# A change to a kernel

A Trainium2 kernel in Tile. Each change is traced through the code before it is run; then its result is given, and at the end why.

## The reference

~~~python
import math
import jax, jax.numpy as jnp
from jax import lax
import numpy as np
D_MODEL = 1024
BATCH = 1
SEQ = 256
DEPTH = 2
N_MIXERS = 2
N_SSD_LAYERS = (DEPTH + 1) // 2
N_SC_LAYERS = DEPTH // 2
RMS_EPS = 1e-5
D_FF = 2816
SSD_EXPAND = 2
SSD_D_INNER = SSD_EXPAND * D_MODEL
SSD_HEAD_DIM = 64
SSD_N_HEADS = SSD_D_INNER // SSD_HEAD_DIM
SSD_N_GROUPS = 4
SSD_HEADS_PER_GROUP = SSD_N_HEADS // SSD_N_GROUPS
SSD_D_STATE = 128
SSD_CONV_W = 4
SSD_CHUNK = 128
SSD_CONV_DIM = SSD_D_INNER + 2 * SSD_N_GROUPS * SSD_D_STATE
SSD_IN_DIM = SSD_D_INNER + SSD_CONV_DIM + SSD_N_HEADS
SSD_DT_MIN = 1e-3
SSD_DT_MAX = 1e-1
SC_CONV_W = 3
kernel_name = "hybrid_ssd_shortconv_macaron"
def rmsnorm(x, w):
    xf = x.astype(jnp.float32)
    inv = lax.rsqrt(jnp.mean(xf * xf, axis=-1, keepdims=True) + RMS_EPS)
    return (xf * inv).astype(x.dtype) * w
def swiglu(h, w_gate, w_up, w_down):
    return (jax.nn.silu(h @ w_gate) * (h @ w_up)) @ w_down
def causal_dwconv(u, w):
    k_w = w.shape[0]
    s = u.shape[1]
    upad = jnp.pad(u, ((0, 0), (k_w - 1, 0), (0, 0)))
    out = upad[:, 0:s] * w[0]
    for k in range(1, k_w):
        out = out + upad[:, k:k + s] * w[k]
    return out
def causal_decay(a_cs):
    t = a_cs.shape[-1]
    seg = a_cs[..., :, None] - a_cs[..., None, :]
    mask = jnp.tril(jnp.ones((t, t), dtype=bool))
    return jnp.exp(jnp.where(mask, seg, -jnp.inf))
def ssd_chunked(x, dt, a, bm, cm):
    b, s = x.shape[0], x.shape[1]
    nc = s // SSD_CHUNK
    G, E, P, L = SSD_N_GROUPS, SSD_HEADS_PER_GROUP, SSD_HEAD_DIM, SSD_CHUNK
    x_dt = x.astype(jnp.float32) * dt[..., None]
    xc = x_dt.reshape(b, nc, L, G, E, P)
    ac = (dt * a).reshape(b, nc, L, G, E).transpose(0, 3, 4, 1, 2)
    bc = bm.astype(jnp.float32).reshape(b, nc, L, G, SSD_D_STATE)
    cc = cm.astype(jnp.float32).reshape(b, nc, L, G, SSD_D_STATE)
    a_cs = jnp.cumsum(ac, axis=-1)
    lmat = causal_decay(a_cs)
    cb = jnp.einsum("bclgn,bcsgn->bgcls", cc, bc)
    y_diag = jnp.einsum("bgcls,bgecls,bcsgep->bclgep", cb, lmat, xc)
    decay_states = jnp.exp(a_cs[..., -1:] - a_cs)
    states = jnp.einsum("bclgn,bgecl,bclgep->bcgepn", bc, decay_states, xc)
    states = jnp.concatenate([jnp.zeros_like(states[:, :1]), states], axis=1)
    chunk_tot = jnp.pad(a_cs[..., -1], ((0, 0), (0, 0), (0, 0), (1, 0)))
    decay_chunk = causal_decay(jnp.cumsum(chunk_tot, axis=-1))
    new_states = jnp.einsum("bgezc,bcgepn->bzgepn", decay_chunk, states)
    prev_states = new_states[:, :-1]
    y_off = jnp.einsum("bclgn,bcgepn,bgecl->bclgep", cc, prev_states, jnp.exp(a_cs))
    return (y_diag + y_off).reshape(b, s, SSD_N_HEADS, P)
def ssd_mixer(h, w_in, conv_w, conv_b, dt_bias, a_log, d_skip, norm_w, w_out):
    b, s, _ = h.shape
    zxbcdt = h @ w_in
    z = zxbcdt[..., :SSD_D_INNER]
    xbc = zxbcdt[..., SSD_D_INNER:SSD_D_INNER + SSD_CONV_DIM]
    dt_raw = zxbcdt[..., SSD_D_INNER + SSD_CONV_DIM:]
    xbc = jax.nn.silu(causal_dwconv(xbc, conv_w) + conv_b)
    gn = SSD_N_GROUPS * SSD_D_STATE
    xs = xbc[..., :SSD_D_INNER].reshape(b, s, SSD_N_HEADS, SSD_HEAD_DIM)
    bm = xbc[..., SSD_D_INNER:SSD_D_INNER + gn].reshape(b, s, SSD_N_GROUPS, SSD_D_STATE)
    cm = xbc[..., SSD_D_INNER + gn:].reshape(b, s, SSD_N_GROUPS, SSD_D_STATE)
    dt = jax.nn.softplus(dt_raw.astype(jnp.float32) + dt_bias.astype(jnp.float32))
    a = -jnp.exp(a_log.astype(jnp.float32))
    y = ssd_chunked(xs, dt, a, bm, cm)
    y = y + xs.astype(jnp.float32) * d_skip.astype(jnp.float32)[:, None]
    y = y.reshape(b, s, SSD_D_INNER)
    g = y * jax.nn.silu(z.astype(jnp.float32))
    gg = g.reshape(b, s, SSD_N_GROUPS, SSD_D_INNER // SSD_N_GROUPS)
    gg = gg * lax.rsqrt(jnp.mean(gg * gg, axis=-1, keepdims=True) + RMS_EPS)
    g = gg.reshape(b, s, SSD_D_INNER).astype(h.dtype) * norm_w
    return g @ w_out
def shortconv_mixer(h, w_in, conv_w, w_out):
    bcu = h @ w_in
    bg = bcu[..., :D_MODEL]
    cg = bcu[..., D_MODEL:2 * D_MODEL]
    u = bcu[..., 2 * D_MODEL:]
    v = causal_dwconv(cg * u, conv_w)
    return (bg * v) @ w_out
def setup_inputs(seed: int = 0) -> dict:
    key = jax.random.key(seed)
    ks = jax.random.split(key, 20)
    f32 = jnp.float32
    nrm = lambda k, shape, fan_in: jax.random.normal(k, shape, f32) * (fan_in ** -0.5)
    x = jax.random.normal(ks[0], (BATCH, SEQ, D_MODEL), f32)
    norm_w = 1.0 + 0.01 * jax.random.normal(ks[1], (DEPTH, 3, D_MODEL), f32)
    ffn_w_gate = nrm(ks[2], (DEPTH, 2, D_MODEL, D_FF), D_MODEL)
    ffn_w_up = nrm(ks[3], (DEPTH, 2, D_MODEL, D_FF), D_MODEL)
    ffn_w_down = nrm(ks[4], (DEPTH, 2, D_FF, D_MODEL), D_FF)
    ssd_w_in = nrm(ks[5], (N_SSD_LAYERS, D_MODEL, SSD_IN_DIM), D_MODEL)
    ssd_conv_w = nrm(ks[6], (N_SSD_LAYERS, SSD_CONV_W, SSD_CONV_DIM), SSD_CONV_W)
    ssd_conv_b = 0.01 * jax.random.normal(ks[7], (N_SSD_LAYERS, SSD_CONV_DIM), f32)
    dt0 = jnp.exp(jax.random.uniform(ks[8], (N_SSD_LAYERS, SSD_N_HEADS), f32)
                  * (math.log(SSD_DT_MAX) - math.log(SSD_DT_MIN)) + math.log(SSD_DT_MIN))
    ssd_dt_bias = dt0 + jnp.log(-jnp.expm1(-dt0))
    ssd_a_log = jnp.log(jax.random.uniform(ks[9], (N_SSD_LAYERS, SSD_N_HEADS), f32, 1.0, 16.0))
    ssd_d = 1.0 + 0.1 * jax.random.normal(ks[10], (N_SSD_LAYERS, SSD_N_HEADS), f32)
    ssd_norm_w = 1.0 + 0.01 * jax.random.normal(ks[11], (N_SSD_LAYERS, SSD_D_INNER), f32)
    ssd_w_out = nrm(ks[12], (N_SSD_LAYERS, SSD_D_INNER, D_MODEL), SSD_D_INNER)
    sc_w_in = nrm(ks[13], (N_SC_LAYERS, D_MODEL, 3 * D_MODEL), D_MODEL)
    sc_conv_w = nrm(ks[14], (N_SC_LAYERS, SC_CONV_W, D_MODEL), SC_CONV_W)
    sc_w_out = nrm(ks[15], (N_SC_LAYERS, D_MODEL, D_MODEL), D_MODEL)
    final_norm_w = 1.0 + 0.01 * jax.random.normal(ks[16], (D_MODEL,), f32)
    return {"x": x, "norm_w": norm_w, "ffn_w_gate": ffn_w_gate, "ffn_w_up": ffn_w_up,
            "ffn_w_down": ffn_w_down, "ssd_w_in": ssd_w_in, "ssd_conv_w": ssd_conv_w,
            "ssd_conv_b": ssd_conv_b, "ssd_dt_bias": ssd_dt_bias, "ssd_a_log": ssd_a_log,
            "ssd_d": ssd_d, "ssd_norm_w": ssd_norm_w, "ssd_w_out": ssd_w_out,
            "sc_w_in": sc_w_in, "sc_conv_w": sc_conv_w, "sc_w_out": sc_w_out,
            "final_norm_w": final_norm_w}
def reference(x, norm_w, ffn_w_gate, ffn_w_up, ffn_w_down, ssd_w_in, ssd_conv_w, ssd_conv_b,
              ssd_dt_bias, ssd_a_log, ssd_d, ssd_norm_w, ssd_w_out, sc_w_in, sc_conv_w,
              sc_w_out, final_norm_w):
    for i in range(DEPTH):
        x = x + 0.5 * swiglu(rmsnorm(x, norm_w[i, 0]), ffn_w_gate[i, 0], ffn_w_up[i, 0], ffn_w_down[i, 0])
        h = rmsnorm(x, norm_w[i, 1])
        j = i // N_MIXERS
        if i % N_MIXERS == 0:
            mix = ssd_mixer(h, ssd_w_in[j], ssd_conv_w[j], ssd_conv_b[j], ssd_dt_bias[j],
                            ssd_a_log[j], ssd_d[j], ssd_norm_w[j], ssd_w_out[j])
        else:
            mix = shortconv_mixer(h, sc_w_in[j], sc_conv_w[j], sc_w_out[j])
        x = x + mix
        x = x + 0.5 * swiglu(rmsnorm(x, norm_w[i, 2]), ffn_w_gate[i, 1], ffn_w_up[i, 1], ffn_w_down[i, 1])
    return rmsnorm(x, final_norm_w)
_drawn_inputs = setup_inputs
def setup_inputs(seed=0):
    import zlib
    import numpy as np
    out = dict(_drawn_inputs(seed))
    spreads = {}
    factors = {'norm_w': 2.96,
     'ssd_conv_b': 4.222,
     'ssd_norm_w': 21.238,
     'final_norm_w': 32.724,
     'ssd_d': 8.0}
    for name, (base, spread) in spreads.items():
        noise = np.random.default_rng([zlib.crc32(name.encode()), seed]).standard_normal(out[name].shape)
        drawn = base * np.exp(spread * noise) if base else spread * noise
        out[name] = __import__('jax').numpy.asarray(drawn.astype(out[name].dtype))
    for name, factor in factors.items():
        out[name] = (out[name] * factor).astype(out[name].dtype)
    return out
~~~

## The kernel

This version passes the check below.

~~~python
from contextlib import ExitStack
import numpy as np
import concourse.bacc as bacc
import concourse.bass as bass
import concourse.tile as tile
from concourse import mybir
from concourse._compat import with_exitstack
from concourse.bass_utils import run_bass_kernel_spmd
F32 = mybir.dt.float32
F32R = mybir.dt.float32r
AF = mybir.ActivationFunctionType
ALU = mybir.AluOpType
P = 128
T = 256
D = 1024
DFF = 2816
KD = D // P
KF = DFF // P
NH = 32
DI = 2048
EPS = 1e-5
UNIT = 8 * P
C_NORM = 0
C_FINAL = C_NORM + 48
C_SSDN = C_FINAL + 8
C_CW = C_SSDN + 16
C_CB = C_CW + 96
C_SCW = C_CB + 24
C_DSK = C_SCW + 24
C_DTB = C_DSK + 16
C_ALOG = C_DTB + 32
C_ALL = C_ALOG + 32
def tile_order():
    o = []
    def col(a, c, ks, w=P):
        o.extend((a, k * P, c, w) for k in ks)
    def heads(cols, nk, last):
        for a, c in cols:
            col(a, c, range(nk - last))
        for a, c in cols:
            col(a, c, range(nk - last, nk))
    def ffn(i, j):
        g, u, d = f"gate{i}{j}", f"up{i}{j}", f"down{i}{j}"
        heads([(g, 0), (u, 0)], KD, 1)
        for m in range(1, KF):
            col(g, m * P, range(KD))
            col(u, m * P, range(KD))
        heads([(d, 0), (d, P)], KF, 2)
        for m in range(2, KD):
            col(d, m * P, range(KF))
    ffn(0, 0)
    s = "ssd_in"
    b0, c0 = DI + DI, DI + DI + 512
    heads([(s, b0), (s, c0)], KD, 1)
    col(s, DI + 3072, range(KD), NH)
    for g in range(1, 4):
        col(s, b0 + g * P, range(KD))
        col(s, c0 + g * P, range(KD))
    for step in SSD_STEPS:
        kind, h = step[0], int(step[1])
        if kind in "xz":
            col(s, (DI if kind == "x" else 0) + (2 * h + int(step[2])) * P, range(KD))
        if kind == "o":
            for k, m in out_order(h, int(step[2])):
                col("ssd_out", m * P, [k])
    ffn(0, 1)
    ffn(1, 0)
    s = "sc_in"
    heads([(s, 0), (s, D), (s, 2 * D)], KD, 1)
    for m in range(1, KD):
        for b in range(3):
            col(s, b * D + m * P, range(KD))
    heads([("sc_out", 0), ("sc_out", P)], KD, 1)
    for m in range(2, KD):
        col("sc_out", m * P, range(KD))
    ffn(1, 1)
    return o
SSD_STEPS = (
    "x00 c0 x01 z00 e0 z01 z10 c1 z11 x10 t0 x11 z20 e1 u0 z21 "
    "x20 y0 x21 d2 t1 z30 e2 z31 u1 "
    "x30 y1 x31 t2 z40 e3 z41 u2 n0 "
    "x40 y2 x41 c2 d3 t3 z50 e4 z51 u3 o00 "
    "x50 y3 o01 x51 t4 o02 z60 e5 z61 u4 n1 o03 "
    "x60 y4 x61 c3 t5 z70 e6 z71 u5 o10 "
    "x70 y5 x71 o11 t6 e7 n2 o12 u6 o13 t7 y6 o20 u7 o21 y7 o22 n3 o23 o30 o31 o32 o33"
).split()
def out_order(g, q):
    ks = range(4 * g, 4 * g + 4)
    if g < 3:
        return [(ks[q], m) for m in range(KD)]
    return [(k, m) for k in ks for m in (2 * q, 2 * q + 1)]
def units():
    us, cur, w, cap = [], [], 0, 2 * P
    for t in tile_order():
        if w + t[3] > cap:
            us.append(cur)
            cur, w = [], 0
            cap = 2 * P if len(us) < 4 else UNIT
        cur.append(t)
        w += t[3]
    us.append(cur)
    return us
class Weights:
    LOOK = 2
    RAW = 5
    def __init__(self, nc, pool, flat, us):
        self.nc, self.pool, self.flat, self.us = nc, pool, flat, us
        self.raw, self.parts = {}, {}
        self.loaded = self.split_to = self.cur = self.idx = 0
        self.off = 0
    def load(self):
        u = self.loaded
        w = sum(t[3] for t in self.us[u])
        r = self.pool.tile([P, UNIT], F32, tag="raw", name=f"raw{u}", bufs=self.RAW)
        src = self.flat[self.off : self.off + P * w].rearrange("(p c) -> p c", p=P)
        self.nc.sync.dma_start(r[:, :w], src)
        self.off += P * w
        self.raw[u] = (r, w)
        self.loaded += 1
    def split(self):
        u = self.split_to
        while self.loaded <= min(u + self.RAW - 1, len(self.us) - 1):
            self.load()
        r, w = self.raw.pop(u)
        hi = self.pool.tile([P, UNIT], F32R, tag="whi", name=f"whi{u}", bufs=self.LOOK + 2)
        lo = self.pool.tile([P, UNIT], F32R, tag="wlo", name=f"wlo{u}", bufs=self.LOOK + 2)
        self.nc.scalar.copy(hi[:, :w], r[:, :w])
        self.nc.vector.tensor_sub(lo[:, :w], r[:, :w], hi[:, :w].bitcast(F32))
        self.parts[u] = (hi, lo)
        self.split_to += 1
    def next(self, a, r0, c0):
        if self.idx == len(self.us[self.cur]):
            self.parts.pop(self.cur)
            self.cur += 1
            self.idx = 0
        while self.split_to <= min(self.cur + self.LOOK, len(self.us) - 1):
            self.split()
        u = self.us[self.cur]
        t = u[self.idx]
        assert t[:3] == (a, r0, c0), (t, a, r0, c0)
        o = sum(x[3] for x in u[: self.idx])
        self.idx += 1
        hi, lo = self.parts[self.cur]
        return hi[:, o : o + t[3]], lo[:, o : o + t[3]]
@with_exitstack
def trunk(ctx: ExitStack, tc: tile.TileContext, xT, flat, par, cst, out):
    nc = tc.nc
    vec, act, pe = nc.vector, nc.scalar, nc.tensor
    const = ctx.enter_context(tc.tile_pool(name="const", bufs=1))
    wp = ctx.enter_context(tc.tile_pool(name="wp", bufs=2))
    big = ctx.enter_context(tc.tile_pool(name="big", bufs=1))
    tmp = ctx.enter_context(tc.tile_pool(name="tmp", bufs=2))
    psum = ctx.enter_context(tc.tile_pool(name="psum", bufs=1, space=bass.MemoryType.PSUM))
    dram = ctx.enter_context(tc.tile_pool(name="dram", bufs=1, space=bass.MemoryType.DRAM))
    W = Weights(nc, wp, flat, units())
    x = const.tile([P, KD, T], F32, tag="x", name="x")
    pr = const.tile([P, C_ALL], F32, tag="pr", name="pr")
    cs = const.tile([P, 3, P], F32, tag="cs", name="cs")
    nc.scalar.dma_start(x[:, 0:4], xT[:, 0:4])
    nc.scalar.dma_start(pr, par)
    nc.scalar.dma_start(x[:, 4:8], xT[:, 4:8])
    nc.scalar.dma_start(cs, cst)
    ident, tri, tris = cs[:, 0], cs[:, 1], cs[:, 2]
    meanD = const.tile([P, P], F32, tag="meanD", name="meanD")
    vec.memset(meanD, 1.0 / D)
    meanG = const.tile([P, P], F32, tag="meanG", name="meanG")
    vec.memset(meanG, 1.0 / 512)
    epst = const.tile([P, 1], F32, tag="eps", name="eps")
    vec.memset(epst, EPS)
    def c(i):
        return pr[:, i : i + 1]
    n = [0]
    def nm(s):
        n[0] += 1
        return f"{s}_{n[0]}"
    def pair():
        return psum.tile([P, 2, 512], F32, tag="pp", name=nm("pp"), bufs=2)
    def single():
        return psum.tile([P, 512], F32, tag="ps", name=nm("ps"), bufs=4)
    def sb(tag, shape, bufs=2, dt=F32):
        return tmp.tile(shape, dt, tag=tag, name=nm(tag), bufs=bufs)
    def mm(ps, a, k, col, xs, first, last):
        hi, lo = W.next(a, k * P, col)
        if last:
            pe.matmul(ps[:, :T], lo, xs[:, 0], start=False, stop=False)
        pe.matmul(ps, hi, xs.rearrange("p a t -> p (a t)"), start=first, stop=last)
        if not last:
            pe.matmul(ps[:, :T], lo, xs[:, 0], start=False, stop=False)
    def mm3(ps, a, k, col, xs, first, last):
        hi, lo = W.next(a, k * P, col)
        pe.matmul(ps, hi, xs[:, 0], start=first, stop=False)
        pe.matmul(ps, hi, xs[:, 1], start=False, stop=False)
        pe.matmul(ps, lo, xs[:, 0], start=False, stop=last)
    def run(f, tgts, nk, xs, last=0):
        for lo_k, hi_k in ((0, nk - last), (nk - last, nk)):
            for ps, a, col in tgts:
                for k in range(lo_k, hi_k):
                    f(ps, a, k, col, xs[k], k == 0, k == nk - 1)
    def hilo(dst, src):
        act.copy(dst[:, 0], src)
        vec.tensor_sub(dst[:, 1], src, dst[:, 0].bitcast(F32))
    st = {}
    def feed(m, widx):
        xm = x[:, m]
        if widx is not None:
            w = c(C_NORM + widx * 8 + m)
            t = big.tile([P, 2, T], F32R, tag="xhl", name=nm("xhl"), bufs=KD)
            act.activation(t[:, 0], xm, AF.Copy, scale=w)
            vec.scalar_tensor_tensor(
                t[:, 1], xm, w, t[:, 0].bitcast(F32), op0=ALU.mult, op1=ALU.subtract
            )
            st.setdefault("xhl", []).append(t)
        if m == 0:
            s = st["sq"] = sb("sqs", [P, T], 2)
            act.activation(s, xm, AF.Square)
        else:
            q = sb("sq", [P, T], 2)
            act.activation(q, xm, AF.Square)
            vec.tensor_add(st["sq"], st["sq"], q)
    def rms_inv(mean, sq):
        ps = single()
        pe.matmul(ps[:, :T], mean, sq, start=True, stop=True)
        r = sb("rt", [P, T], 1)
        act.activation(r, ps[:, :T], AF.Sqrt, bias=epst)
        v = sb("inv", [P, T], 2)
        vec.reciprocal(v, r)
        return v
    def residual(m, ps, scale, widx):
        xm = x[:, m]
        t = sb("u4", [P, T], 2)
        vec.scalar_tensor_tensor(t, ps[:, T:], scale, xm, op0=ALU.mult, op1=ALU.add)
        vec.scalar_tensor_tensor(xm, ps[:, :T], scale, t, op0=ALU.mult, op1=ALU.add)
        feed(m, widx)
    def both(a):
        return a.unsqueeze(1).broadcast_to([P, 2, T])
    def ffn(i, j, nxt):
        xs = st.pop("xhl")
        sq = st.pop("sq")
        g, u, d = f"gate{i}{j}", f"up{i}{j}", f"down{i}{j}"
        acts = []
        inv = None
        for m in range(KF):
            pp = pair()
            run(mm, [(pp[:, 0], g, m * P), (pp[:, 1], u, m * P)], KD, xs, 1 if m == 0 else 0)
            if m == 0:
                inv = rms_inv(meanD, sq)
            pb = sb("t2a", [P, 2, T], 2)
            act.copy(pb, pp[:, :, T:])
            s = sb("t2b", [P, 2, T], 3)
            vec.tensor_add(s, pp[:, :, :T], pb)
            vec.tensor_mul(s, s, both(inv))
            sg = sb("u3", [P, T], 2)
            act.activation(sg, s[:, 0], AF.Silu)
            vec.tensor_mul(sg, sg, s[:, 1])
            t = big.tile([P, 2, T], F32R, tag="blk", name=nm("ac"), bufs=KF)
            hilo(t, sg)
            acts.append(t)
        project(d, KF, acts, 2, 0.5, nxt)
    def project(a, nk, ins, last, scale, nxt, head=2):
        ps = [single() for _ in range(head)]
        run(mm, [(ps[m], a, m * P) for m in range(head)], nk, ins, last)
        for m in range(head):
            residual(m, ps[m], scale, nxt)
        for m in range(head, KD):
            p1 = single()
            run(mm, [(p1, a, m * P)], nk, ins)
            residual(m, p1, scale, nxt)
    def ssd(nxt):
        xs = st.pop("xhl")
        sq = st.pop("sq")
        ea = sb("ea", [P, NH], 1)
        act.activation(ea, pr[:, C_ALOG : C_ALOG + NH], AF.Exp)
        cw = sb("cw", [P, 120], 1)
        vec.tensor_scalar_mul(cw, pr[:, C_CW : C_CW + 120], 0.5)
        def conv_silu(dst, u, ct):
            a = sb("u2", [P, T], 3)
            def w(k):
                return cw[:, ct * 4 + k : ct * 4 + k + 1]
            act.activation(a, u, AF.Identity, bias=cw[:, 96 + ct : 97 + ct], scale=w(3))
            for sh in (1, 2, 3):
                vec.scalar_tensor_tensor(
                    a[:, sh:], u[:, : T - sh], w(3 - sh), a[:, sh:], op0=ALU.mult, op1=ALU.add
                )
            th = sb("u3", [P, T], 2)
            act.activation(th, a, AF.Tanh)
            vec.scalar_tensor_tensor(dst, th, 1.0, a, op0=ALU.add, op1=ALU.mult)
        b0, c0 = 2 * DI, 2 * DI + 512
        bT = [sb(f"bT{g}", [P, T], 1) for g in range(4)]
        cT = [sb(f"cT{g}", [P, T], 1) for g in range(4)]
        cbm = [sb(f"cbm{g}", [P, 2, P], 1) for g in range(4)]
        bk = [sb(f"bk{g}", [P, P], 1) for g in range(4)]
        raw = [None] * 4
        def bc(g):
            pp = pair()
            run(
                mm3,
                [(pp[:, 0, :T], "ssd_in", b0 + g * P), (pp[:, 1, :T], "ssd_in", c0 + g * P)],
                KD, xs, 1 if g == 0 else 0,
            )
            return pp
        def bc_norm(g, pp):
            raw[g] = sb("bc", [P, 2, T], 3)
            vec.tensor_mul(raw[g], pp[:, :, :T], both(inv))
        def bc_conv(g):
            conv_silu(bT[g], raw[g][:, 0], 16 + g)
            conv_silu(cT[g], raw[g][:, 1], 20 + g)
        def renorm(m):
            f = sb("u1", [P, T], 3)
            vec.tensor_mul(f, x[:, m], inv)
            w = c(C_NORM + 8 + m)
            t = big.tile([P, 2, T], F32R, tag="blk", name=nm("xn"), bufs=KF)
            act.activation(t[:, 0], f, AF.Copy, scale=w)
            vec.scalar_tensor_tensor(
                t[:, 1], f, w, t[:, 0].bitcast(F32), op0=ALU.mult, op1=ALU.subtract
            )
            return t
        def dt_path():
            pt = single()
            for b in range(2):
                pe.transpose(pt[:, b * NH : (b + 1) * NH], db[:NH, b * P : (b + 1) * P], ident[:NH, :NH])
            v, e, s, z, q, dt = (sb(f"dt{k}", [P, 2, NH], 1) for k in range(6))
            vec.tensor_add(
                v,
                pt[:, : 2 * NH].rearrange("p (b h) -> p b h", b=2),
                pr[:, C_DTB : C_DTB + NH].unsqueeze(1).broadcast_to([P, 2, NH]),
            )
            vec.scalar_tensor_tensor(e, v, -1.0, v, op0=ALU.mult, op1=ALU.max)
            act.activation(e, e, AF.Exp, scale=-1.0)
            vec.tensor_scalar_add(s, e, 2.0)
            vec.reciprocal(s, s)
            vec.tensor_mul(s, e, s)
            vec.tensor_mul(z, s, s)
            vec.tensor_scalar_mul(q, z, 1.0 / 15)
            for k in (13, 11, 9, 7, 5, 3):
                vec.scalar_tensor_tensor(q, q, 1.0 / k, z, op0=ALU.add, op1=ALU.mult)
            vec.scalar_tensor_tensor(q, q, 1.0, s, op0=ALU.add, op1=ALU.mult)
            vec.tensor_scalar_max(v, v, 0.0)
            vec.scalar_tensor_tensor(dt, q, 2.0, v, op0=ALU.mult, op1=ALU.add)
            ac = sb("ac", [P, 2, NH], 1)
            vec.scalar_tensor_tensor(
                ac, dt, -1.0, ea.unsqueeze(1).broadcast_to([P, 2, NH]), op0=ALU.mult, op1=ALU.mult
            )
            return dt, ac
        def decay_path(dt, ac):
            pa = single()
            pe.matmul(pa[:, : 2 * NH], tri, ac.rearrange("p b h -> p (b h)"), start=True, stop=True)
            pe.matmul(pa[:, 2 * NH : 3 * NH], tris, ac[:, 0], start=True, stop=True)
            pc = single()
            for b in range(2):
                pe.matmul(pc[:NH, b * P : (b + 1) * P], ac[:, b], tri, start=True, stop=True)
            at = sb("at", [P, T], 1)
            act.copy(at[:NH], pc[:NH, :T])
            ad = dram.tile([NH, T], F32, tag="ad", name="ad")
            nc.scalar.dma_start(ad, at[:NH])
            acs = sb("acs", [P, 2, NH], 1)
            vec.tensor_copy(acs, pa[:, : 2 * NH].rearrange("p (b h) -> p b h", b=2))
            dd = sb("dd", [P, NH], 1)
            act.activation(dd, pa[:, 2 * NH : 3 * NH], AF.Exp)
            vec.tensor_mul(dd, dd, dt[:, 0])
            return acs, dd, ad
        def cb_path(g):
            pcb = single()
            for ch in range(2):
                sl = slice(ch * P, (ch + 1) * P)
                pe.matmul(pcb[:, sl], bT[g][:, sl], cT[g][:, sl], start=True, stop=True)
            pe.transpose(pcb[:, T : T + P], bT[g][:, :P], ident)
            vec.tensor_mul(
                cbm[g],
                pcb[:, :T].rearrange("p (b t) -> p b t", b=2),
                tri.unsqueeze(1).broadcast_to([P, 2, P]),
            )
            act.copy(bk[g], pcb[:, T : T + P])
        pp = bc(0)
        inv = rms_inv(meanD, sq)
        pdt = single()
        run(mm, [(pdt[:NH], "ssd_in", DI + 3072)], KD, xs)
        db = sb("db", [P, T], 1)
        act.copy(db[:NH], pdt[:NH, T:])
        vec.tensor_add(db[:NH], pdt[:NH, :T], db[:NH])
        vec.tensor_mul(db[:NH], db[:NH], inv[:NH])
        bc_norm(0, pp)
        pp = bc(1)
        xn = [renorm(m) for m in range(4)]
        bc_norm(1, pp)
        with tc.high_priority(offset=400):
            dt, ac = dt_path()
        pp = bc(2)
        xn += [renorm(m) for m in range(4, 8)]
        with tc.high_priority(offset=400):
            acs, dd, ad = decay_path(dt, ac)
        bc_norm(2, pp)
        bc_conv(0)
        pp = bc(3)
        bc_conv(1)
        bc_norm(3, pp)
        xh, zh, gp = {}, {}, {}
        xdt, xdec, mt, ce, acb, state = {}, {}, {}, {}, {}, {}
        outs = [None] * 16
        def bcast(h):
            a = acb[h] = sb("acb", [P, 4, T], 2)
            nc.scalar.dma_start(a, ad[4 * h : 4 * h + 4].partition_broadcast(P))
        def do_x(h, e):
            if e == 0:
                xh[h] = big.tile([P, 2, T], F32, tag="blk", name=nm("xs"), bufs=KF)
            ps = single()
            run(mm3, [(ps[:, :T], "ssd_in", DI + (2 * h + e) * P)], KD, xn)
            conv_silu(xh[h][:, e], ps[:, :T], 2 * h + e)
        def do_z(h, e):
            if e == 0:
                zh[h] = big.tile([P, 2, T], F32, tag="blk", name=nm("zs"), bufs=KF)
            ps = single()
            run(mm3, [(ps[:, :T], "ssd_in", (2 * h + e) * P)], KD, xn)
            th = sb("u3", [P, T], 2)
            act.activation(th, ps[:, :T], AF.Tanh, scale=0.5)
            vec.scalar_tensor_tensor(zh[h][:, e], th, 1.0, ps[:, :T], op0=ALU.add, op1=ALU.mult)
        def do_t(h):
            pt = single()
            for ch in range(2):
                for e in range(2):
                    pe.transpose(
                        pt[:, ch * T + e * P : ch * T + (e + 1) * P],
                        xh[h][:, e, ch * P : (ch + 1) * P],
                        ident,
                    )
            ptv = pt.rearrange("p (c h q) -> p c h q", c=2, h=4)
            hs = slice(4 * h, 4 * h + 4)
            a = xdt[h] = sb("t2a", [P, 2, 4, 64], 2)
            for ch in range(2):
                for q in range(4):
                    act.activation(
                        a[:, ch, q], ptv[:, ch, q], AF.Copy, scale=dt[:, ch, 4 * h + q : 4 * h + q + 1]
                    )
            b = xdec[h] = sb("xdec", [P, 4, 64], 2)
            vec.tensor_mul(b, ptv[:, 0], dd[:, hs].unsqueeze(2).broadcast_to([P, 4, 64]))
        def do_e(h):
            g = h // 2
            a = acb[h]
            e = mt[h] = sb("mt", [P, 4, T], 2)
            for q in range(4):
                for ch in range(2):
                    sl = slice(ch * P, (ch + 1) * P)
                    hd = 4 * h + q
                    vec.tensor_scalar(
                        e[:, q, sl], a[:, q, sl], acs[:, ch, hd : hd + 1], 0.0,
                        op0=ALU.subtract, op1=ALU.min,
                    )
            act.activation(e, e, AF.Exp)
            vec.tensor_mul(
                e, e, cbm[g].rearrange("p b t -> p (b t)").unsqueeze(1).broadcast_to([P, 4, T])
            )
            f = ce[h] = sb("t2b", [P, 4, P], 3)
            act.activation(f, a[:, :, P:], AF.Exp)
            vec.tensor_mul(f, f, cT[g][:, P:].unsqueeze(1).broadcast_to([P, 4, P]))
            if h + 2 < 8:
                bcast(h + 2)
        def do_u(h):
            ps = single()
            pe.matmul(
                ps[:, :T], bk[h // 2], xdec[h].rearrange("p h q -> p (h q)"), start=True, stop=True
            )
            s = state[h] = sb("state", [P, T], 2)
            act.copy(s, ps[:, :T])
        def do_y(h):
            g = h // 2
            s = state[h]
            py = single()
            for ch in range(2):
                for e in range(2):
                    for b in range(2):
                        hd = 2 * e + b
                        o = py[64 * b : 64 * b + 64, e * T + ch * P : e * T + (ch + 1) * P]
                        pe.matmul(
                            o, xdt[h][:, ch, hd], mt[h][:, hd, ch * P : (ch + 1) * P],
                            start=True, stop=ch == 0,
                        )
                        if ch == 1:
                            pe.matmul(
                                o, s[:, hd * 64 : (hd + 1) * 64], ce[h][:, hd], start=False, stop=True
                            )
            for e in range(2):
                m = 2 * h + e
                y = sb("u4", [P, T], 2)
                vec.scalar_tensor_tensor(
                    y, xh[h][:, e], c(C_DSK + m), py[:, e * T : (e + 1) * T], op0=ALU.mult, op1=ALU.add
                )
                z = zh[h][:, e]
                vec.scalar_tensor_tensor(z, y, 0.5, z, op0=ALU.mult, op1=ALU.mult)
                if m % 4 == 0:
                    gp[g] = sb("gsq", [P, T], 2)
                    act.activation(gp[g], z, AF.Square)
                else:
                    q = sb("sq", [P, T], 2)
                    act.activation(q, z, AF.Square)
                    nc.gpsimd.tensor_add(gp[g], gp[g], q)
        def group_norm(g):
            iv = rms_inv(meanG, gp[g])
            for m in range(4 * g, 4 * g + 4):
                z = zh[m // 2][:, m % 2]
                f = sb("u4", [P, T], 2)
                vec.scalar_tensor_tensor(f, z, c(C_SSDN + m), iv, op0=ALU.mult, op1=ALU.mult)
                if g < 2:
                    t = big.tile([P, 2, T], F32R, tag="xhl", name=nm("gn"), bufs=KD)
                else:
                    t = big.tile([P, 2, T], F32R, tag="blk", name=nm("gn"), bufs=KF)
                outs[m] = t
                hilo(t, f)
        acc = []
        def do_o(g, q):
            if not acc:
                acc.extend([pair(), pair()])
            for k, m in out_order(g, q):
                hi, lo = W.next("ssd_out", k * P, m * P)
                o = acc[m // 4][:, m % 4 // 2, m % 2 * T : (m % 2 + 1) * T]
                xk = outs[k]
                pe.matmul(o, hi, xk[:, 0], start=k == 0 and m % 2 == 0, stop=False)
                pe.matmul(o, hi, xk[:, 1], start=False, stop=False)
                pe.matmul(o, lo, xk[:, 0], start=False, stop=k == 15 and m % 2 == 1)
                if k == 15 and m % 2 == 1:
                    for mm_ in (m - 1, m):
                        xm = x[:, mm_]
                        o = acc[m // 4][:, m % 4 // 2, mm_ % 2 * T : (mm_ % 2 + 1) * T]
                        vec.tensor_add(xm, o, xm)
                        feed(mm_, nxt)
        bcast(0)
        bcast(1)
        todo = {
            "x": do_x, "z": do_z, "t": do_t, "e": do_e, "u": do_u, "y": do_y, "n": group_norm,
            "c": cb_path, "d": bc_conv, "o": do_o,
        }
        for step in SSD_STEPS:
            todo[step[0]](*map(int, step[1:]))
    def shortconv(nxt):
        xs = st.pop("xhl")
        sq = st.pop("sq")
        outs = []
        inv = inv2 = None
        for m in range(KD):
            ps = [single() for _ in range(3)]
            run(mm3, [(ps[b][:, :T], "sc_in", b * D + m * P) for b in range(3)], KD, xs, 1 if m == 0 else 0)
            if m == 0:
                inv = rms_inv(meanD, sq)
                inv2 = sb("inv2", [P, T], 1)
                vec.tensor_mul(inv2, inv, inv)
            q = sb("u1", [P, T], 3)
            act.copy(q, ps[1][:, :T])
            vec.tensor_mul(q, ps[2][:, :T], q)
            vec.tensor_mul(q, q, inv2)
            v = sb("u2", [P, T], 3)
            def w(k):
                return c(C_SCW + m * 3 + k)
            act.activation(v, q, AF.Copy, scale=w(2))
            for sh in (1, 2):
                vec.scalar_tensor_tensor(
                    v[:, sh:], q[:, : T - sh], w(2 - sh), v[:, sh:], op0=ALU.mult, op1=ALU.add
                )
            vec.tensor_mul(v, ps[0][:, :T], v)
            vec.tensor_mul(v, v, inv)
            t = big.tile([P, 2, T], F32R, tag="blk", name=nm("sv"), bufs=KF)
            hilo(t, v)
            outs.append(t)
        project("sc_out", KD, outs, 1, 1.0, nxt)
    for m in range(KD):
        feed(m, 0)
    ffn(0, 0, 1)
    ssd(2)
    ffn(0, 1, 3)
    ffn(1, 0, 4)
    shortconv(5)
    ffn(1, 1, None)
    inv = rms_inv(meanD, st.pop("sq"))
    for m in range(KD):
        o = sb("u5", [P, T], 2)
        vec.scalar_tensor_tensor(o, x[:, m], c(C_FINAL + m), inv, op0=ALU.mult, op1=ALU.mult)
        nc.sync.dma_start(out[m * P : (m + 1) * P], o)
def per_channel(a):
    a = np.asarray(a, np.float32)
    t = a.shape[-1] // P
    return a.reshape(-1, t, P).transpose(2, 0, 1)
def kernel(**inputs):
    z = {k: np.asarray(v) for k, v in inputs.items()}
    src = {"ssd_in": z["ssd_w_in"][0], "ssd_out": z["ssd_w_out"][0],
           "sc_in": z["sc_w_in"][0], "sc_out": z["sc_w_out"][0]}
    for i in range(2):
        for j in range(2):
            src[f"gate{i}{j}"] = z["ffn_w_gate"][i, j]
            src[f"up{i}{j}"] = z["ffn_w_up"][i, j]
            src[f"down{i}{j}"] = z["ffn_w_down"][i, j]
    us = units()
    flat = np.empty(sum(P * t[3] for u in us for t in u), np.float32)
    o = 0
    for u in us:
        w = sum(t[3] for t in u)
        blk = flat[o : o + P * w].reshape(P, w)
        cc = 0
        for a, r0, c0, wd in u:
            blk[:, cc : cc + wd] = src[a][r0 : r0 + P, c0 : c0 + wd]
            cc += wd
        o += P * w
    xT = np.ascontiguousarray(z["x"][0].reshape(T, KD, P).transpose(2, 1, 0))
    par = np.concatenate(
        [
            per_channel(z["norm_w"]).reshape(P, 48),
            per_channel(z["final_norm_w"]).reshape(P, 8),
            per_channel(z["ssd_norm_w"]).reshape(P, 16),
            per_channel(z["ssd_conv_w"]).transpose(0, 2, 1).reshape(P, 96),
            per_channel(z["ssd_conv_b"]).reshape(P, 24),
            per_channel(z["sc_conv_w"]).transpose(0, 2, 1).reshape(P, 24),
            per_channel(np.repeat(z["ssd_d"][0], 64)).reshape(P, 16),
            np.broadcast_to(z["ssd_dt_bias"], (P, NH)),
            np.broadcast_to(z["ssd_a_log"], (P, NH)),
        ],
        axis=1,
    )
    par = np.ascontiguousarray(par)
    i = np.arange(P)
    cst = np.stack(
        [i[:, None] == i[None], i[:, None] <= i[None], i[:, None] > i[None]], axis=1
    ).astype(np.float32)
    arrays = {"xT": xT, "flat": flat, "par": par, "cst": cst}
    nc = bacc.Bacc("TRN2", target_bir_lowering=False, num_devices=1)
    args = [
        nc.dram_tensor(k, a.shape, mybir.dt.from_np(a.dtype), kind="ExternalInput").ap()
        for k, a in arrays.items()
    ]
    out = nc.dram_tensor("out", (D, T), F32, kind="ExternalOutput").ap()
    with tile.TileContext(nc) as tc:
        trunk(tc, *args, out)
    r = run_bass_kernel_spmd(nc, [arrays], core_ids=[0])
    return np.ascontiguousarray(np.asarray(r.results[0]["out"]).T).reshape(1, T, D)
~~~

## The check

Each version is built for the chip and then run in the instruction-level simulator with its race detector on. The run must end, and the outputs must be finite and agree with the reference within bounds. A version can fail by a data race, a semaphore race, a deadlock, NaN or inf, wrong values, a read of memory that it has not written, or a refusal by the build. The simulator fills memory that was never written with NaN and refuses most reads of bytes that still belong to an earlier tile. Tile gives a tile its slot at its first write; tiles of one tag take their slots in the order in which the code first writes them, while other ready work may be reordered; a deadlock over slots is found when the kernel is built. The race detector takes semaphore waits and drains, with what follows from them, as order. Queue order serves between TensorE's matmuls and transposes, except in the row-tile case below; on another engine it does not order a compute instruction's write after an earlier compute instruction's read, whatever the distance. It also counts as data races, when nothing orders them, two engines on one PSUM bank and 32-partition quadrant, reads included; two matmuls from different row tiles of one tiling mode into one bank and quadrant; and two Pool instructions in which different Q7 cores both read or both write the same 16 partitions, the cores being counted from each operand's start partition. A wait on an engine's compute instruction covers its earlier compute instructions. Most reads of SBUF or PSUM bytes last written under another tensor's name are refused, padding included.

## Change 1, to the kernel above

~~~diff
--- before.py
+++ after.py
@@ -76,14 +76,14 @@
     ffn(1, 1)
     return o
 SSD_STEPS = (
-    "x00 c0 x01 z00 e0 z01 z10 c1 z11 x10 t0 x11 z20 e1 u0 z21 "
-    "x20 y0 x21 d2 t1 z30 e2 z31 u1 "
-    "x30 y1 x31 t2 z40 e3 z41 u2 n0 "
-    "x40 y2 x41 c2 d3 t3 z50 e4 z51 u3 o00 "
-    "x50 y3 o01 x51 t4 o02 z60 e5 z61 u4 n1 o03 "
-    "x60 y4 x61 c3 t5 z70 e6 z71 u5 o10 "
-    "x70 y5 x71 o11 t6 e7 n2 o12 u6 o13 t7 y6 o20 u7 o21 y7 o22 n3 o23 o30 o31 o32 o33"
+    "d0 d1 x00 x01 z00 x10 x11 c0 z01 d2 x20 x21 t0 c1 x30 x31 z10 d3 x40 x41 t1 z11 x50 x51 c2 "
+    "x60 x61 c3 x70 x71 "
+    "e0 e1 z20 u0 z21 y0 t2 z30 e2 u1 z31 y1 t3 z40 e3 u2 n0 z41 y2 t4 z50 e4 u3 z51 y3 t5 o00 "
+    "e5 o01 u4 n1 z60 y4 t6 o02 e6 z61 u5 o03 y5 t7 z70 e7 o10 u6 n2 z71 o11 y6 o12 u7 o13 o20 "
+    "y7 o21 o22 n3 o23 o30 o31 o32 o33"
 ).split()
+SILU_TILES = 4
+RELU_HEADS = 2
 def out_order(g, q):
     ks = range(4 * g, 4 * g + 4)
     if g < 3:
@@ -163,8 +163,10 @@
     ident, tri, tris = cs[:, 0], cs[:, 1], cs[:, 2]
     meanD = const.tile([P, P], F32, tag="meanD", name="meanD")
     vec.memset(meanD, 1.0 / D)
-    meanG = const.tile([P, P], F32, tag="meanG", name="meanG")
-    vec.memset(meanG, 1.0 / 512)
+    ones = const.tile([P, 2], F32, tag="ones", name="ones")
+    vec.memset(ones, 1.0)
+    mhalf = const.tile([P, 2], F32, tag="mhalf", name="mhalf")
+    vec.memset(mhalf, -0.5)
     epst = const.tile([P, 1], F32, tag="eps", name="eps")
     vec.memset(epst, EPS)
     def c(i):
@@ -225,6 +227,22 @@
         v = sb("inv", [P, T], 2)
         vec.reciprocal(v, r)
         return v
+    def tok_inv(scale, sq):
+        ps = single()
+        for b in range(2):
+            pe.matmul(
+                ps[:, 2 * b : 2 * b + 2], sq[:, b * P : (b + 1) * P], ones, start=True, stop=True
+            )
+        v = sb("tv", [P, 2], 2)
+        act.activation(v, ps[:, 0:4:2], AF.Identity, bias=epst, scale=scale)
+        nc.gpsimd.tensor_tensor(v, v, mhalf, op=ALU.pow)
+        q = single()
+        for b in range(2):
+            pe.matmul(
+                q[:, b * P : (b + 1) * P], v[:, b : b + 1].broadcast_to([P, P]), ident,
+                start=True, stop=True,
+            )
+        return q[:, :T]
     def residual(m, ps, scale, widx):
         xm = x[:, m]
         t = sb("u4", [P, T], 2)
@@ -270,20 +288,16 @@
         sq = st.pop("sq")
         ea = sb("ea", [P, NH], 1)
         act.activation(ea, pr[:, C_ALOG : C_ALOG + NH], AF.Exp)
-        cw = sb("cw", [P, 120], 1)
-        vec.tensor_scalar_mul(cw, pr[:, C_CW : C_CW + 120], 0.5)
         def conv_silu(dst, u, ct):
             a = sb("u2", [P, T], 3)
             def w(k):
-                return cw[:, ct * 4 + k : ct * 4 + k + 1]
-            act.activation(a, u, AF.Identity, bias=cw[:, 96 + ct : 97 + ct], scale=w(3))
+                return c(C_CW + ct * 4 + k)
+            act.activation(a, u, AF.Identity, bias=c(C_CB + ct), scale=w(3))
             for sh in (1, 2, 3):
                 vec.scalar_tensor_tensor(
                     a[:, sh:], u[:, : T - sh], w(3 - sh), a[:, sh:], op0=ALU.mult, op1=ALU.add
                 )
-            th = sb("u3", [P, T], 2)
-            act.activation(th, a, AF.Tanh)
-            vec.scalar_tensor_tensor(dst, th, 1.0, a, op0=ALU.add, op1=ALU.mult)
+            act.activation(dst, a, AF.Silu)
         b0, c0 = 2 * DI, 2 * DI + 512
         bT = [sb(f"bT{g}", [P, T], 1) for g in range(4)]
         cT = [sb(f"cT{g}", [P, T], 1) for g in range(4)]
@@ -371,7 +385,8 @@
             )
             act.copy(bk[g], pcb[:, T : T + P])
         pp = bc(0)
-        inv = rms_inv(meanD, sq)
+        inv = sb("inv", [P, T], 2)
+        act.copy(inv, tok_inv(1.0 / D, sq))
         pdt = single()
         run(mm, [(pdt[:NH], "ssd_in", DI + 3072)], KD, xs)
         db = sb("db", [P, T], 1)
@@ -389,9 +404,7 @@
         with tc.high_priority(offset=400):
             acs, dd, ad = decay_path(dt, ac)
         bc_norm(2, pp)
-        bc_conv(0)
         pp = bc(3)
-        bc_conv(1)
         bc_norm(3, pp)
         xh, zh, gp = {}, {}, {}
         xdt, xdec, mt, ce, acb, state = {}, {}, {}, {}, {}, {}
@@ -410,9 +423,13 @@
                 zh[h] = big.tile([P, 2, T], F32, tag="blk", name=nm("zs"), bufs=KF)
             ps = single()
             run(mm3, [(ps[:, :T], "ssd_in", (2 * h + e) * P)], KD, xn)
-            th = sb("u3", [P, T], 2)
-            act.activation(th, ps[:, :T], AF.Tanh, scale=0.5)
-            vec.scalar_tensor_tensor(zh[h][:, e], th, 1.0, ps[:, :T], op0=ALU.add, op1=ALU.mult)
+            z = zh[h][:, e]
+            if 2 * h + e < SILU_TILES:
+                act.activation(z, ps[:, :T], AF.Silu)
+            else:
+                th = sb("u3", [P, T], 2)
+                act.activation(th, ps[:, :T], AF.Tanh, scale=0.5)
+                vec.scalar_tensor_tensor(z, th, 1.0, ps[:, :T], op0=ALU.add, op1=ALU.mult)
         def do_t(h):
             pt = single()
             for ch in range(2):
@@ -423,7 +440,6 @@
                         ident,
                     )
             ptv = pt.rearrange("p (c h q) -> p c h q", c=2, h=4)
-            hs = slice(4 * h, 4 * h + 4)
             a = xdt[h] = sb("t2a", [P, 2, 4, 64], 2)
             for ch in range(2):
                 for q in range(4):
@@ -431,7 +447,10 @@
                         a[:, ch, q], ptv[:, ch, q], AF.Copy, scale=dt[:, ch, 4 * h + q : 4 * h + q + 1]
                     )
             b = xdec[h] = sb("xdec", [P, 4, 64], 2)
-            vec.tensor_mul(b, ptv[:, 0], dd[:, hs].unsqueeze(2).broadcast_to([P, 4, 64]))
+            for q in range(4):
+                act.activation(
+                    b[:, q], ptv[:, 0, q], AF.Copy, scale=dd[:, 4 * h + q : 4 * h + q + 1]
+                )
         def do_e(h):
             g = h // 2
             a = acb[h]
@@ -444,7 +463,8 @@
                         e[:, q, sl], a[:, q, sl], acs[:, ch, hd : hd + 1], 0.0,
                         op0=ALU.subtract, op1=ALU.min,
                     )
-            act.activation(e, e, AF.Exp)
+            act.activation(e[:, :RELU_HEADS], e[:, :RELU_HEADS], AF.Exp, scale=-1.0)
+            act.activation(e[:, RELU_HEADS:], e[:, RELU_HEADS:], AF.Exp)
             vec.tensor_mul(
                 e, e, cbm[g].rearrange("p b t -> p (b t)").unsqueeze(1).broadcast_to([P, 4, T])
             )
@@ -484,7 +504,10 @@
                     y, xh[h][:, e], c(C_DSK + m), py[:, e * T : (e + 1) * T], op0=ALU.mult, op1=ALU.add
                 )
                 z = zh[h][:, e]
-                vec.scalar_tensor_tensor(z, y, 0.5, z, op0=ALU.mult, op1=ALU.mult)
+                if m < SILU_TILES:
+                    vec.tensor_mul(z, y, z)
+                else:
+                    vec.scalar_tensor_tensor(z, y, 0.5, z, op0=ALU.mult, op1=ALU.mult)
                 if m % 4 == 0:
                     gp[g] = sb("gsq", [P, T], 2)
                     act.activation(gp[g], z, AF.Square)
@@ -493,7 +516,7 @@
                     act.activation(q, z, AF.Square)
                     nc.gpsimd.tensor_add(gp[g], gp[g], q)
         def group_norm(g):
-            iv = rms_inv(meanG, gp[g])
+            iv = tok_inv(1.0 / 512, gp[g])
             for m in range(4 * g, 4 * g + 4):
                 z = zh[m // 2][:, m % 2]
                 f = sb("u4", [P, T], 2)
~~~

### Trace

1. The diff, in order.
 - `SSD_STEPS` is reordered. It drives both `tile_order` and the step loop, so the weight stream, the tag order and the slots all follow it. Two constants are added.
 - `meanG` goes; `ones` and `mhalf`, both [P,2], arrive.
 - `tok_inv` is new: two `ps` banks, one `tv` tile and a Pool `pow`.
 - `conv_silu` loses `cw`, its `u3` tile and the tanh form, and uses Silu.
 - `inv` in `ssd` comes from `tok_inv` through `act.copy`.
 - `bc_conv(0)` and `bc_conv(1)` become steps `d0 d1`, after `bc_norm(3, pp)`.
 - `do_z` and `do_y` split at m < 4.
 - `do_t` forms `xdec` with four ACT copies.
 - `do_e` exponentiates heads 0..1 with `scale=-1.0` and heads 2..3 as before.
 - `group_norm` reads `iv` from PSUM.

2. Step list. All of x00..x71, z00..z71 and o00..o33 occur once, and `tile_order` iterates the same list, so the assert in `W.next` is met. Producers: d0 and d1 precede c0 and c1, d2 precedes c2, d3 precedes c3, c3 precedes e6. z61 precedes y6 and z71 precedes y7. n0 precedes o00, n2 precedes o20, n3 precedes o23, and o23 reads `outs` 8..11 (g = 2), which n2 wrote. Every read has its writer.

3. Slots of `blk` (22). After all x steps there are 8 `xn`, 8 `xh`, `zh0` and `zh1`: 18. z20 makes 19, y0 frees one, z30 makes 19, y1 frees one, z40 makes 19, and n0 frees `zh0` and `zh1`. At n2 there are 8 + 2 + 4 + 4 new = 18. It fits.

4. Two-slot tags. `xdt` and `xdec`: t0, t1, then t2 after u0 and y0; t3 after u1 and y1; t7 after y5. `mt`: e0, e1, e2 after y0, e7 after y5. `state`: u2 after y1, u7 after y6. `acb`: the broadcast for h+2 follows the last reads in `do_e(h)`. Each reuse follows its predecessor's readers in code order.

5. Does `bc` (3 slots) deadlock? `raw[3]` is first written in `bc_norm(3, pp)` and needs the slot of `raw[0]`, whose readers, `conv_silu(bT[g], raw[g][:, 0], 16 + g)` for g = 0, now stand later in the code. Those readers need `raw[0]`, `pr`, a `u2` slot and `bT0`/`cT0`; none depends on `raw[3]`. The two `pp` slots are 2 tiles, and `pp` is next taken at o00. The steps d0 are ready while the multiply waits, and ready work may be moved ahead. No cycle follows.

6. `tok_inv` arithmetic. With `sq[:, b*P:(b+1)*P]` stationary and `ones` moving, the output is [128 tokens, 2] of column sums. Columns 0..1 and 2..3 share a bank, and the second `start=True` clears bits but not data, as the Trainium skill's PSUM page states; nothing accumulates there. `ps[:, 0:4:2]` is [P,2]. `Identity` with `scale` and `epst` gives mean + eps, and the power with `mhalf` gives the inverse root. `v` is SBUF, so Pool touches no PSUM. Then `v` broadcast, transposed against `ident`, gives q[m,n] = v[n], the layout that `inv` had. `ones` and `mhalf` are written by memsets first.

7. Operands of the consumer: in `group_norm`, z and the scalar are SBUF and `iv` is the only PSUM tensor, within the limit of one for VectorE. The `single` tag has four banks; `tok_inv` holds two. The page does not rule on a zero-step stationary operand or on `pow` for Pool; every later dim is a step and count, so a step of 0 is expressible.

8. `conv_silu`: previously half weights with (tanh+1)*a, which is silu of 2a. Now full weights and Silu of a, the same function, with `C_CB` = `C_CW` + 96 matching the old bias index 96+ct. `do_z`: tiles 0..3 hold silu(z) and `do_y` multiplies y*z; others hold 2 silu(z) and keep 0.5. The threshold `SILU_TILES` is the same index in both. Consistent.

9. `do_t`: `dd[:, 4*h+q]` is [P,1] and scales `ptv[:, 0, q]`, [P,64]. That is the old product head by head.

10. `do_e`. The unchanged loop runs `for q in range(4)` and writes `op0=ALU.subtract, op1=ALU.min` with 0.0, so every head holds e = min(a_cs[t] − a_cs[s], 0). For t > s this is negative; for t < s it is 0. Question: does any line make heads 0..1 the negated quantity that `scale=-1.0` would need? The only writer of `e` before the exponential is that loop; no branch on `RELU_HEADS` stands in it. So for q = 0, 1 the result is exp(a_cs[s] − a_cs[t]) where t > s: a growth in place of a decay. Heads 2..3 are right. The later product with `cbm` masks only t < s, where the exponential is 1, so the mask does not hide the large values.

11. How large? `norm_w` is scaled by 2.96, so `dt_raw` has a spread near 3. `dt_bias` lies between about −6.9 and −2.25. With a bias near −4.6, mean softplus is about 0.13; times a near 8 and 128 steps, the span is about 133. For a bias near −2.5 and a near 15 it passes 1000. Sixteen of the 32 heads have q in 0..1, so some spans exceed 88.7, the fp32 limit of exp. The exponential then gives +inf inside the causal triangle. The product with nonzero `cbm` of either sign gives ±inf, and the matmul in `do_y`, `mt[h][:, hd, ...]`, sums infinities of both signs into NaN.

12. From there: `y` feeds `z`, Square, `gp`, `tok_inv`, the residual and `out`. The non-finite values cannot be washed out, since the later ops are products and sums.

13. Ranking. The `do_e` fault is arithmetic and met on every schedule, first at e0 or e1 (or whichever head first spans more than 88.7). The `bc` reordering and the `pow` operand remain lesser doubts, and no ordering hole appeared. With smaller spans the result would be plain wrong values, but the input scales make overflow the expected form. The forecast is non-finite values arising at the exponential in `do_e`.

Verdict before the run: it produces NaN or inf (chance of passing: 3 in 100).

### Result

The version produced NaN or inf.

~~~text
NonfiniteError: dt.float32@mt_288_3208_set:[[1024, 128], [1, 512]]_acted has 1022 nonfinite elements, 1.5594482421875%
~~~

## Trying a fix

Step 10 found this fault. `mt_288` is the `e` tile of `do_e`; the 512 elements per partition are heads 0..1, and 1022 of 65536 is the printed 1.559 percent. A repair must give those heads the negated clamp, a ReLU as `RELU_HEADS` intends, keeping `scale=-1.0`.

~~~diff
--- before.py
+++ after.py
@@ -460,8 +460,14 @@
                     sl = slice(ch * P, (ch + 1) * P)
                     hd = 4 * h + q
-                    vec.tensor_scalar(
-                        e[:, q, sl], a[:, q, sl], acs[:, ch, hd : hd + 1], 0.0,
-                        op0=ALU.subtract, op1=ALU.min,
-                    )
+                    if q < RELU_HEADS:
+                        act.activation(
+                            e[:, q, sl], a[:, q, sl], AF.Relu,
+                            bias=acs[:, ch, hd : hd + 1], scale=-1.0,
+                        )
+                    else:
+                        vec.tensor_scalar(
+                            e[:, q, sl], a[:, q, sl], acs[:, ch, hd : hd + 1], 0.0,
+                            op0=ALU.subtract, op1=ALU.min,
+                        )
             act.activation(e[:, :RELU_HEADS], e[:, :RELU_HEADS], AF.Exp, scale=-1.0)
             act.activation(e[:, RELU_HEADS:], e[:, RELU_HEADS:], AF.Exp)
~~~

For heads 0..1 the ReLU gives max(acs - a, 0), so the exponential with `scale=-1.0` equals the old decay and never exceeds 1. Heads 2..3 keep their form. Two engines now write disjoint parts of one `mt` tile; no slot is added. The remaining risk lies in code after the first `do_e`, above all `iv` read from PSUM in `group_norm`, but no fault is visible there. A pass is likely. Chance of passing: 89 in 100.

The patched version passed the check.

The run confirms the sign repair under the simulator's inputs and race detector; the patched version was not run on a chip. The patch cures the fault: heads 0..1 now get a decay. The negated clamp was not the only possible repair, though the text before the patch says a repair must give it: a plain `AF.Exp` on the old clamp would also restore the decay, but it would give up the split that `RELU_HEADS` makes. It gives up no part of the change, adds only a branch inside the existing loop, and no second place with this slip shows in the printed code.

## Why change 1 failed

The rule is that `scale` multiplies the input before the function, as the Trainium skill's page on ScalarE activation states with func(scale * in + bias). Here the exponent must be the clamped a_cs[t] − a_cs[s], so `scale=-1.0` is right only on the negated clamp. Elsewhere it can be wanted for itself: `dt_path` takes `AF.Exp` with `scale=-1.0` of the absolute value of `v`. In the kernel before the change, all four heads of the clamp went to one plain `AF.Exp`, so the exponent stayed at or below 0. A chip would be harmed too, since it computes the same wrong sign, though no chip run is shown.

The trace in hindsight. Step 10 decided it, by asking which line negates heads 0 and 1 and finding none; its cause is the real one.

Step 2 is false in "o23 reads `outs` 8..11": for g = 2, `out_order(2, 3)` gives only k = 11, so o23 reads `outs[11]`; o20 to o22 read 8 to 10. All come from n2, so nothing changes.

The spans in step 11 are estimates; no drawn values are printed. The NaN in steps 11 and 12 was not observed: the message stops at the exponential. The reason in step 12, "the later ops are products and sums", is also false: the `pow` in `tok_inv`, Silu, Sqrt and the reciprocal follow, and a power of -0.5 turns inf into 0. The verdict does not rest on it.

The patched version keeps the step list, the `raw[3]` slot reuse, the Pool `pow` and the zero-step stationary operand. It passed, so build and simulator accept them; that settles nothing for a chip.

To carry over. When a change flips the sign of an activation's `scale` for part of a tile and the result is to stay the same, check that the line producing its input was negated for that same part. Where the exponential is a decay, check also that the exponent stays at or below 0 before the mask.
